# A change to a kernel

A Trainium2 kernel in raw Bass. Each change is traced through the code before it is run; then its result is given, and at the end why.

## The inputs

From the reference program:

~~~python
D_MODEL = 1024
BATCH = 1
SEQ = 2048
DEPTH = 1
D_MIX = D_MODEL
DN_WIDTH = D_MIX // 2
DN_HEADS = 4
DN_HEAD_DIM = DN_WIDTH // DN_HEADS
DN_CONV = 4
DN_CHUNK = 64
CF_WIDTH = D_MIX - DN_WIDTH
CF_KERNEL = 31
IN_COLS = 4 * DN_WIDTH + 2 * DN_HEADS + 2 * CF_WIDTH
N_GROUPS = 8
EXPERTS_PER_GROUP = 8
N_EXPERTS = N_GROUPS * EXPERTS_PER_GROUP
TOP_K = 2
D_EXPERT = D_MODEL // 2
MOE_BLOCK = 128
EPS = 1e-6
N_MOD = 6
kernel_name = "hybrid_deltanet_conformer_hmoe_block"
F32 = jnp.float32
_drawn_inputs = setup_inputs
def setup_inputs(seed: int = 0) -> dict:
    key = jax.random.key(seed)
    ks = jax.random.split(key, 32)
    L, D = DEPTH, D_MODEL
    nrm = lambda k, shape, s: jax.random.normal(k, shape, F32) * s
    gain = lambda k, shape: 1.0 + 0.02 * jax.random.normal(k, shape, F32)
    dt = jnp.exp(jax.random.uniform(ks[7], (L, DN_HEADS), F32) * (math.log(0.1) - math.log(1e-3)) + math.log(1e-3))
    return {
        "x": nrm(ks[0], (BATCH, SEQ, D), 1.0),
        "c": nrm(ks[1], (BATCH, D), 1.0),
        "w_ada": nrm(ks[2], (L, D, N_MOD * D), 0.5 * D ** -0.5),
        "b_ada": nrm(ks[3], (L, N_MOD * D), 0.02),
        "norm_pre_mix": gain(ks[4], (L, D)),
        "norm_post_mix": gain(ks[5], (L, D)),
        "w_in": nrm(ks[6], (L, D, IN_COLS), D ** -0.5),
        "dn_conv_w": nrm(ks[8], (L, DN_CONV, 3 * DN_WIDTH), DN_CONV ** -0.5),
        "dn_a_log": jnp.log(jax.random.uniform(ks[9], (L, DN_HEADS), F32, 1.0, 16.0)),
        "dn_dt_bias": dt + jnp.log(-jnp.expm1(-dt)),
        "dn_norm_w": gain(ks[10], (L, DN_HEAD_DIM)),
        "cf_pw1_b": nrm(ks[11], (L, 2 * CF_WIDTH), 0.02),
        "cf_dw_w": nrm(ks[12], (L, CF_KERNEL, CF_WIDTH), CF_KERNEL ** -0.5),
        "cf_dw_b": nrm(ks[13], (L, CF_WIDTH), 0.02),
        "cf_ln_w": gain(ks[14], (L, CF_WIDTH)),
        "cf_ln_b": nrm(ks[15], (L, CF_WIDTH), 0.02),
        "w_out": nrm(ks[16], (L, D_MIX, D), D_MIX ** -0.5),
        "norm_pre_ffn": gain(ks[17], (L, D)),
        "norm_post_ffn": gain(ks[18], (L, D)),
        "w_router_group": nrm(ks[19], (L, D, N_GROUPS), D ** -0.5),
        "b_router_group": nrm(ks[20], (L, N_GROUPS), 0.01),
        "w_router_expert": nrm(ks[21], (L, D, N_EXPERTS), D ** -0.5),
        "b_router_expert": nrm(ks[22], (L, N_EXPERTS), 0.01),
        "w_gate": nrm(ks[23], (L, N_EXPERTS, D, D_EXPERT), D ** -0.5),
        "w_up": nrm(ks[24], (L, N_EXPERTS, D, D_EXPERT), D ** -0.5),
        "w_down": nrm(ks[25], (L, N_EXPERTS, D_EXPERT, D), D_EXPERT ** -0.5),
    }
def setup_inputs(seed=0):
    import zlib
    import numpy as np
    out = dict(_drawn_inputs(seed))
    spreads = {}
    factors = {'cf_ln_b': 2.693, 'norm_post_ffn': 8.0, 'b_router_expert': 2.887}
    for name, (base, spread) in spreads.items():
        noise = np.random.default_rng([zlib.crc32(name.encode()), seed]).standard_normal(out[name].shape)
        drawn = base * np.exp(spread * noise) if base else spread * noise
        out[name] = __import__('jax').numpy.asarray(drawn.astype(out[name].dtype))
    for name, factor in factors.items():
        out[name] = (out[name] * factor).astype(out[name].dtype)
    return out
~~~

## The kernel

This version passes the check below. Parts that the changes do not touch are left out, as marked.

~~~python
import itertools
from contextlib import ExitStack
import numpy as np
import concourse.bass as bass
from concourse import mybir
from concourse.alu_op_type import AluOpType as ALU
P = 128
SEQ, D = 2048, 1024
NCH = SEQ // P
KD = D // P
HEADS, HD = 4, 128
DNW = HEADS * HD
# ... lines 13 to 23 left out
DE = 512
KE = DE // P
EPS = 1e-6
ROOT_D = float(D) ** 0.5
HB = P // 2
PAIRS = NE // 2
GROUPS, EACH = 11, 4
FULL = 9
LONG, SHORT = 2 * GROUPS, EACH * GROUPS
POS = LONG + SHORT
SHORTS = [j for j in range(SHORT) if j < EACH * FULL or j % EACH != EACH - 1]
QB = P // 4
STEPS = 2 * SEQ // HB + GROUPS + len(SHORTS) - GROUPS
I_START = POS
I_SHORT = I_START + LONG + 1
I_STEP = I_SHORT + SHORT
I_COLS = I_STEP + STEPS + 1
# ... lines 41 to 43 left out
ADA = 6 * D // 512
ADA_FIRST = 4
ADA_EARLY = ADA - 2
PT = 32
# ... lines 48 to 53 stand in the diff
SLOT = 3 * KD * DE
FORCED = float(1 << 18)
FIRST_RANK, LAST_RANK = GROUPS, NE - 1
F32, BF16, I32, U32 = mybir.dt.float32, mybir.dt.bfloat16, mybir.dt.int32, mybir.dt.uint32
# ... lines 58 to 64 left out
CH_LNW, CH_LNB = CH_DWB + CFG, CH_DWB + 2 * CFG
CH_COLS = CH_DWB + 3 * CFG
C_ID, C_UI, C_US, C_LS, C_ONE, C_LV = 0, 1, 2, 3, 4, 5
# ... lines 68 to 80 left out
    seen, at = {}, {}
    for h, half in BLOCKS:
        way = (side_at(src, h, half), side_at(dst, h, half))
        at[h, half] = (way[0], seen.get(way, 0))
# ... lines 85 to 94 left out
def build_mixer(nc, t, r, dram):
    sems = []
    with ExitStack() as own:
        def sb(name, shape, dt=F32):
            return own.enter_context(nc.sbuf_tensor(name, shape, dt))
        def sem(name):
            sems.append(nc.alloc_semaphore(name))
            return sems[-1]
# ... lines 103 to 114 left out
        x1 = sb("x1", [P, D])
# ... lines 116 to 154 left out
        def ps(name, shape):
            return own.enter_context(nc.psum_tensor(name, shape, F32))
# ... lines 157 to 168 left out
        (x_loaded, x_ss, x_var, x_rstd, xn_ready, xnT_ps, hT_ready) = map(sem, (
            "x_loaded", "x_ss", "x_var", "x_rstd", "xn_ready", "xnT_ps", "hT_ready"))
        (cfa_ps, cfb_ps, q_ps, k_ps, v_ps, z_ps) = map(sem, (
            "cfa_ps", "cfb_ps", "q_ps", "k_ps", "v_ps", "z_ps"))
        (cfa_evac, cfb_evac, q_evac, k_evac, v_evac, z_evac) = map(sem, (
            "cfa_evac", "cfb_evac", "q_evac", "k_evac", "v_evac", "z_evac"))
        halo_dn, halo_cf, glu_done, cf_tap, dn_tap, z_ready = map(sem, (
            "halo_dn", "halo_cf", "glu_done", "cf_tap", "dn_tap", "z_ready"))
        (ba_biased, ba_neg, ba_exp, ba_ln, beta_den, softplus, g_ready, gU_ready, dec_ps, gates_ps,
         dec_exp, gates_exp, EU_masked, EU_ready) = map(sem, (
            "ba_biased", "ba_neg", "ba_exp", "ba_ln", "beta_den", "softplus", "g_ready", "gU_ready",
            "dec_ps", "gates_ps", "dec_exp", "gates_exp", "EU_masked", "EU_ready"))
        (qkv_act, qk_sq, kr_ps, vr_ps, ssq_ps, ssn_ready, ssk_ready, ssk_eps, k_copied, kdec_ready,
         k_scale, sqk_ready, vs_ready, kk_ps, attn_ps, KT_ready, attnT_ready) = map(sem, (
            "qkv_act", "qk_sq", "k_rows_ps", "v_rows_ps", "ssq_ps", "ssn_ready", "ssk_ready", "ssk_eps",
            "k_copied", "kdec_ready", "k_scale", "sqk_ready", "vs_ready", "kk_ps", "attn_ps", "KT_ready", "attnT_ready"))
        (strict_ready, g0_ready, v0_ready, d0_ps, d0_ready, el_ps, v_ready, dn_ready, p6_ps, p6_ready, n6_ps,
         m_ready) = map(sem, (
            "strict_ready", "g0_ready_", "v0_ready", "d0_ps", "d0_ready", "elimination_ps", "v_ready_", "dn_ready",
            "p6_ps", "p6_ready", "n6_ps", "m_ready"))
        (kS_ps, eS_ready, x_ready, oS_ps, vn_ps, vn_ready, oa_ps, dS_ps, S_decayed, S_ready, o_step, o_ss, o_rs,
         o_gated, oT_ps, oT_ready) = map(sem, (
            "kS_ps", "eS_ready", "xv_ready", "oS_ps", "vn_ps", "vn_ready", "oa_ps", "dS_ps", "S_decayed", "S_ready",
            "o_step", "o_ss", "o_rs", "o_gated", "oT_ps", "oT_ready"))
        csum_half, csum_ready, vsum_half, vsum_ready = map(sem, (
            "channel_sum_half", "channel_sum", "square_sum_half", "square_sum"))
        (mean_ps, xc_ready, xc_sq, var_ps, lnr_var, lnr_ready, lnd_ready, lnr_ps, cfn_ready, cf_ready) = map(sem, (
            "mean_ps", "xc_ready", "xc_sq", "var_ps", "lnr_var", "lnr_ready", "lnd_ready", "lnr_ps", "cfn_ready",
            "cf_ready"))
        (xr_loaded, mix_ps, mix_ss, mix_var, mix_rstd, mix_normed, x1_ready, x1_ss, x1_var, x1_rstd,
         h2n_ready, x1_out, h2n_out, h2T_ps, h2T_ready, lg_ps, lg_ready, lg_out, o_den, consts_set) = map(sem, (
            "xr_loaded", "mix_ps", "mix_ss", "mix_var", "mix_rstd", "mix_normed", "x1_ready", "x1_ss",
            "x1_var", "x1_rstd", "h2n_ready", "x1_out", "h2n_out", "h2T_ps", "h2T_ready", "lg_ps",
            "lg_ready", "lg_out", "o_den", "consts_set"))
        inverse_step = sem("inverse_step")
        choice_step, early_in = sem("choice_step"), sem("early_logits_in")
        params_in, rows_in, late_in, bias_in, vector_once, tensor_once, scalar_once = map(sem, (
            "params_in", "rows_in", "late_params_in", "bias_in", "vector_once", "tensor_once", "scalar_once"))
        ONCE = {name: (signal, n + 1) for signal, names in (
            (vector_once, ("bias_cleared", "selc_set", "masks_placed", "masks_set", "adab_set", "params_set", "scale1_0", "scale1_1",
                           "scale2_0", "scale2_1", "early_tot", "picked", "first_ready", "h2T_late")),
            (tensor_once, ("adab_ps", "early_ps", "picked_ps")), (scalar_once, ("c_silu", "decay_exp")))
            for n, name in enumerate(names)}
        wa_in = [sem(f"w_ada_in{n}") for n in range(ADA_FIRST)]
        win_in = [sem(f"w_in_in{n}") for n in range(6)]
        wout_in = [sem("w_out_in0"), sem("w_out_in1")]
        ada_ps, part_read, sum_ps, sum_read, g2_out = map(sem, (
            "ada_ps", "ada_part_read", "ada_sum_ps", "ada_sum_read", "g2_out"))
        ident = t.cst[:, C_ID, :]
# ... lines 218 to 222 left out
        x1d = dram["x1"].rearrange("(n p) d -> n p d", p=P)
# ... lines 224 to 234 left out
        def _(sp):
# ... lines 236 to 238 left out
            def load_xr(i):
# ... lines 240 to 242 left out
                sp.dma_start(x1[:], chunk(xd, i)).then_inc(xr_loaded, 16)
            def stores(i):
                sp.wait_ge(x1_ready, i + 1)
                sp.dma_start(chunk(x1d, i), x1[:]).then_inc(x1_out, 16)
# ... lines 247 to 263 left out
            for n, (first, last) in enumerate(WIN_PARTS):
# ... lines 265 to 269 left out
                sp.dma_start(t.win[:, :, first:last], dram["w_in"][:, :, first:last]).then_inc(win_in[n], 16)
# ... lines 271 to 296 left out
            sp.dma_start(t.ids0, dram["ids"]).then_inc(early_in, 16)
# ... lines 298 to 310 left out
        def _(pe):
# ... lines 312 to 442 left out
            def first_transposes(i):
                pe.wait_ge(g0_ready, i + 1)
                pe.sem_inc(inverse_step, 1)
# ... lines 446 to 733 left out
        def _(act):
# ... lines 735 to 738 left out
            def front_hT(j, first=0, last=KD):
                act.wait_ge(xnT_ps, j + 1)
                act.wait_ge(z_ps, j)
                for k in range(first, last):
                    ins = act.activation(hT[:, k, :], pj[1 - k // 4][:, k % 4, :], ACT.Identity, bias=t.B1[:, k:k + 1],
                                         scale=t.A1[:, k:k + 1])
# ... lines 745 to 807 left out
            def ln_act(i, first=0, last=CFG, routed=None):
                act.wait_ge(cfn_ready, i + 1)
                act.wait_ge(lg_ps, i if routed is None else routed)
                for g in range(first, last):
                    ins = act.activation(mixT[:, HEADS + g, :], xc[:, g, :], ACT.Silu,
                                         bias=t.chp[:, CH_LNB + g:CH_LNB + g + 1],
                                         scale=t.chp[:, CH_LNW + g:CH_LNW + g + 1])
# ... lines 815 to 833 left out
            def last_p_evac(i):
                act.wait_ge(p6_ps, i + 1)
                act.wait_ge(n6_ps, i)
                act.activation(P6[rows(1), :, :], b5[rows(1), 0:2, :].rearrange("p a (b c) -> p (a b) c", b=2),
                               ACT.Copy, scale=-1.0).then_inc(p6_ready, 1)
# ... lines 839 to 850 left out
            def x1_squares(i):
                act.wait_ge(x1_ready, i + 1)
                act.activation(junk[:], x1[:], ACT.Square, accum_out=ss2).then_inc(x1_ss, 1)
            def h2(i, first=0, last=KD):
                act.wait_ge(h2T_ps, i + 1)
                for k in range(first, last):
                    ins = act.activation(mixT[:, k, :], wideT[:, k, :], ACT.Identity, bias=t.B2[:, k:k + 1],
                                         scale=t.A2[:, k:k + 1])
                if last == KD:
                    ins.then_inc(h2T_ready, 1)
            def h2_half(i):
                act.wait_ge(h2T_ps, i + 1)
                for k in range(KD // 2):
                    ins = act.activation(mixT[:, k, :], wideT[:, k, :], ACT.Identity, bias=t.B2[:, k:k + 1],
                                         scale=t.A2[:, k:k + 1])
                ins.then_inc(h2T_ready, 1)
            def h2_aside(i, first, last):
# ... lines 868 to 870 left out
                for k in range(first, last):
                    ins = act.activation(glut_zn[:, k, :], pj[k // 4][:, k % 4, :], ACT.Identity, bias=t.B2[:, k:k + 1],
                                         scale=t.A2[:, k:k + 1])
# ... lines 874 to 999 left out
            front_gates(0)
            front_hT(1)
            ada_evac(5)
            front_decays(0)
            turn(0, False, True, True)
            act.wait_ge(sum_read, ADA_EARLY)
            with act.Fori(1, NCH - 2) as i:
                turn(i, True, True, True)
            turn(NCH - 2, True, True, False)
            last_turn(NCH - 1)
        @block.gpsimd
        def _(pool):
            def rsqrt_row(src, mid, dst, after, var, done, j):
                pool.wait_ge(after, j + 1)
                pool.tensor_tensor(mid, src, eps_d, ALU.add).then_inc(var, 1)
                pool.wait_ge(var, j + 1)
# ... lines 1016 to 1076 left out
            def ln_rstd(i):
# ... lines 1078 to 1081 left out
                pool.tensor_tensor(lnd, ident, lnr[:].to_broadcast([P, P]), ALU.mult).then_inc(lnd_ready, 1)
# ... lines 1083 to 1148 left out
        def _(dve):
# ... lines 1150 to 1303 left out
            def h2(i):
# ... lines 1305 to 1400 left out
            def pick_first():
# ... lines 1402 to 1407 left out
                dve.tensor_scalar(first_at[0:NE, :], first_pick[0:NE, :], first_rank[0:NE, :], None, ALU.is_equal).then_inc(vector_once, 1)
            def place_first():
                dve.wait_ge(*ONCE["picked_ps"])
                dve.wait_ge(*ONCE["picked"])
                dve.tensor_copy(r.first[:], e_ids).then_inc(vector_once, 1)
# ... lines 1413 to 1453 left out
            LATE, FIRST_LATE, LAST_LATE = 27, 20, 30
# ... lines 1455 to 1457 left out
            dve.tensor_reduce(selc[:], ident[:, 0:P:PT], AXX, ALU.add).then_inc(vector_once, 1)
# ... lines 1459 to 1513 left out
def load_long(eng, r, dram, m, expert, u):
    dst = r.longdn[u][:] if m == 2 else r.longgu[u][:, m * KD:(m + 1) * KD, :]
    eng.dma_start(dst.rearrange("p k f -> p (k f)"), weights_of(dram, m, expert)).then_inc(r.long_in[m][u], 16)
# ... lines 1517 to 1523 left out
def routing_programs(r, t, dram):
    def sem(name):
        return t.ctx.enter_context(t.nc.semaphore(name))
# ... lines 1527 to 1543 left out
    ge, eq, ohg, sel, oh1, oh2, ew, gs, tot, W = c.ge, c.eq, c.ohg, c.sel, c.oh1, c.oh2, c.ew, c.gs, c.tot, c.W
# ... lines 1545 to 1556 left out
    dk2, rowf, stepf, idf = (in_slot(2, NCH) for _ in range(4))
# ... lines 1558 to 1566 left out
    step, shifted, gexp, need_e2, e2, m_ready, rank_ps, perm_ready, order_ps, diag_ready, base_ps = map(
        sem, ("route_step", "group_shifted", "group_exp", "gap_ready", "gap_exp", "choices_ready",
              "rank_ps", "perm_ready", "order_ps", "diag_ready", "base_ps"))
    where_ready, row_made, step_pool, step_dve, table_ps, rankers_set = map(sem, (
        "where_ready", "row_made", "step_made_pool", "step_made_dve", "table_ps", "rankers_set"))
    info_ready, ready = sem("info_ready"), sem("route_ready")
    begun_ready, short_ps = sem("begun_ready"), sem("short_ps")
    setup_set, counts_bf, sums_step, sums_ready = map(sem, ("setup_set", "counts_in_bf16", "sums_step", "sums_ready"))
# ... lines 1575 to 1581 left out
    away = in_slot(len(turns_act), STEPS + 2)
    negid = in_slot(2, NCH)
    step_away, step_act, negid_set = sem("steps_away_made"), sem("step_made_act"), sem("minus_id_set")
    def route_sync(sp):
        sp.wait_ge(info_ready, 1)
        short = short_expert(sp, r, 1)
        for m in range(3):
            sp.wait_ge(r.short_in[m], 16)
# ... lines 1590 to 1595 stand in the diff
        pool.memset(rank_at[:], -1.0)
        for row, (narrow, half, wide) in ((widths, (QB, HB, P - QB)), (recips, (128.0, 64.0, 128.0 / 3)), (least, (1.0, 1.0, 1.0)),
                                          (lane_of, (AT_WIDTH, 2 * AT_WIDTH, 3 * AT_WIDTH + AT_ROW))):
            long, short = in_groups(row)
            pool.memset(long[:, :, 0], float(wide))
            pool.memset(long[:, :, 1], float(half) + (2.0 * AT_ROW if row is lane_of else 0.0))
            pool.memset(short[:, :, 0], float(narrow))
            pool.memset(short[:, 0:FULL, 1:], float(half))
            pool.memset(short[:, FULL:, 1:EACH - 1], float(half))
            pool.memset(short[:, FULL:, EACH - 1], 0.0 if row is least else float(half))
# ... lines 1606 to 1608 left out
        pool.memset(lanes[:, FULL:, EACH - 1], -float(AT_STEP)).then_inc(setup_set, 1)
# ... lines 1610 to 1617 left out
        pool.memset(r.xg[:], 0.0).then_inc(r.cleared, 1)
# ... lines 1619 to 1625 left out
        pool.wait_ge(ready, 1)
        pool.wait_ge(r.cleared, 1)
        pool.indirect_dma_start(out=r.xg[:], out_offset=None, in_=dram["h2"],
                                in_offset=bass.IndirectOffsetOnAxis(ap=r.tok[:, 0:1], axis=0),
                                bounds_check=SEQ - 1, oob_is_err=False).then_inc(r.x_in, 16)
    def route_scalar(act):
# ... lines 1632 to 1637 left out
        for a, places in enumerate(ACT_AT):
            own_turns = [(a * len(places) + m, PIECE * a + n) for m, n in enumerate(places)]
            for m, n in own_turns:
                act.activation(away[:, m, :], srow[:], ACT.Abs, bias=stepf[:, n // NCH, n % NCH:n % NCH + 1],
                               scale=-1.0).then_inc(step_away, 1)
            for m, n in own_turns:
                act.wait_ge(step_away, m + 1)
                act.activation(stepoh[:, n, :], away[:, m, :], ACT.Relu, bias=idf[:, n // NCH, n % NCH:n % NCH + 1],
                               scale=negid[:, n // NCH, n % NCH:n % NCH + 1]).then_inc(step_act, 1)
    def route_tensor(pe):
# ... lines 1648 to 1657 left out
        for half in range(2):
# ... lines 1659 to 1664 left out
        pe.matmul(ip[0:1, POS:POS + STEPS + 1], begun[:], t.cst[:, C_ID, 0:STEPS + 1], start=True, stop=True).then_inc(short_ps, 1)
# ... lines 1666 to 1669 left out
        for n in range(2 * NCH):
# ... lines 1671 to 1673 left out
            if n in turns_pool:
                pe.wait_ge(step_pool, turns_pool.index(n) + 1)
            elif n in turns_act:
                pe.wait_ge(step_act, turns_act.index(n) + 1)
            else:
                pe.wait_ge(step_dve, turns_dve.index(n) + 1)
# ... lines 1680 to 1683 left out
    def route_vector(dve):
        count = [0]
        def then(ins):
            count[0] += 1
            ins.then_inc(step, 1)
            dve.wait_ge(step, count[0])
# ... lines 1690 to 1712 left out
        dve.tensor_scalar(perm[0:NE, :], rank_at[0:NE, :], rankcol[0:NE, :], None,
                          ALU.is_equal).then_inc(perm_ready, 1)
        dve.wait_ge(order_ps, 1)
        dve.wait_ge(perm_ready, 1)
        dve.tensor_copy(r.info[0:1, 0:POS], ip[0:1, 0:POS]).then_inc(info_ready, 1)
# ... lines 1718 to 1741 left out
        dve.tensor_copy(r.info[0:1, I_START:I_SHORT], starts[0:1, :]).then_inc(info_ready, 1)
        dve.tensor_copy(r.info[0:1, I_SHORT:I_STEP], from_one[0:1, LONG:]).then_inc(info_ready, 1)
# ... lines 1744 to 1748 left out
        dve.tensor_scalar(r.info[0:1, I_STEP:I_STEP + STEPS + 1], ip[0:1, POS:POS + STEPS + 1], -1.0, None, ALU.add).then_inc(info_ready, 1)
# ... lines 1750 to 1773 left out
        dve.scalar_tensor_tensor(rowf[:], done_rows, float(QB), ranki[:], ALU.mult, ALU.add).then_inc(where_ready, 1)
        dve.wait_ge(where_ready, 1)
        rows_of = rowf[:].rearrange("p k t -> p (k t)")
        def row_onehots(first):
            dve.tensor_tensor(rowoh[:, first:first + PIECE, :], over_heads(rowio[:], PIECE),
                              over_cols(rows_of[:, first:first + PIECE], P), ALU.is_equal).then_inc(row_made, 1)
# ... lines 1780 to 1783 left out
        for first in range(0, 2 * NCH, PIECE):
            row_onehots(first)
            for n in turns_dve:
                if first <= n < first + PIECE:
# ... lines 1788 to 1792 left out
        then(dve.reciprocal(r.wts[:, :, 0], gs))
        then(dve.tensor_tensor(r.wts[:, :, 1], r.wts[:, :, 0], ew, ALU.mult))
        dve.wait_ge(info_ready, 4)
        dve.wait_ge(table_ps, 1)
        then(dve.tensor_scalar(free[:], tb[:, 0:STEPS + 2], 0.0, float(FREE_ROW + 1), ALU.is_equal, ALU.mult))
        then(dve.scalar_tensor_tensor(r.ids[:].bitcast(I32), tb[:, 0:STEPS + 2], -1.0, free[:], ALU.add, ALU.add))
# ... lines 1799 to 1807 stand in the diff
            return own.enter_context(nc.sbuf_tensor(name, shape, dt))
        def sem(name):
            return t.ctx.enter_context(nc.semaphore(name))
        xg, xT = r.xg, t.scratch[:, 0:D].rearrange("p (k c) -> p k c", k=KD)
        y, hs = t.scratch[:, D:2 * D], t.scratch[:, 2 * D:2 * D + DE]
        hT = t.scratch[:, 2 * D + DE:2 * D + 2 * DE].rearrange("p (k c) -> p k c", k=KE)
        gcol, scol = r.gcol, sb("scatter_rows", [P, 1], U32)
        gu_ps, x_ps, y_ps = (own.enter_context(nc.psum_tensor(n, [P, 2, DE], F32)) for n in ("gate_up_ps", "xT_ps", "y_ps"))
# ... lines 1816 to 1818 left out
        hp = own.enter_context(nc.psum_tensor("hidT_ps", [P, KE, P], F32))
        yp = [y_ps[:, n, :] for n in range(2)]
        moe_ps = [gu_ps, x_ps, y_ps]
        cleared, gcol_set, x_in = r.cleared, r.gcol_set, r.x_in
        (scol_set, y_out, xT_ps, xT_ready, gate_done, up_done, silu_done, hid_ready,
         hidT_done, hidT_ready, y0_done, y1_done, y0_ready, y1_ready) = map(sem, (
            "scatter_rows_set", "y_out", "xT_done", "xT_ready", "gate_done",
            "up_done", "silu_done", "hid_ready", "hidT_done", "hidT_ready", "y0_done", "y1_done", "y0_ready",
# ... lines 1827 to 1832 stand in the diff
        junk2 = xT[:].rearrange("p k c -> p (k c)")
# ... lines 1834 to 1849 stand in the diff
        x1d = dram["x1"].rearrange("(n p) d -> p n d", p=P)
        od = dram["out"].rearrange("o (n p) d -> (o n) p d", p=P)
        ident = t.cst[:, C_ID, :]
        SIDES = ((slice(0, QB), (slice(QB, HB), slice(HB, HB + QB), slice(HB + QB, P))), (slice(0, HB), (slice(HB, P),)))
        def start_of(eng, a):
            return eng.value_load(r.info[0:1, bass.ds(a + I_START, 1)], min_val=0, max_val=STEPS)
        def end_of(eng, a):
# ... lines 1857 to 1863 stand in the diff
            route_sync(sp)
            freed = (gate_done, up_done, y1_done)
            def behind(n, following, next_short, v, a=None, u=None):
                end = sp.value_load(r.info[0:1, bass.ds(following + I_SHORT, 1)], min_val=1, max_val=STEPS)
                short = short_expert(sp, r, next_short)
                if a is not None:
                    last, long = end_of(sp, a), long_expert(sp, r, a + 2)
                for m in range(3):
                    sp.wait_ge(r.short_in[m], 16 * (n + 2))
                    sp.wait_ge(freed[m], end)
                    if a is not None:
                        sp.wait_ge(freed[m], last)
# ... lines 1876 to 1881 left out
            with sp.Fori(0, FULL - 1) as g:
# ... lines 1883 to 1886 left out
            for n in range(EACH * (FULL - 1), len(SHORTS) - 2):
                g, e = divmod(SHORTS[n], EACH)
                u = 0 if e == 0 else 1 if SHORTS[n + 1] // EACH > g else None
                if u is not None and 2 * g + u + 2 < LONG:
# ... lines 1891 to 1915 stand in the diff
            route_gpsimd(pool)
            info_known(pool)
            steps = steps_of(pool)
            def gather(s):
                pool.wait_ge(x_in, 16 * s)
                pool.wait_ge(xT_ps, 2 * s)
                pool.tensor_copy(gcol[:], r.tok[:, bass.ds(s, 1)]).then_inc(gcol_set, 1)
                pool.wait_ge(gcol_set, s)
                pool.wait_ge(cleared, 1)
                pool.indirect_dma_start(out=xg[:], out_offset=None, in_=dram["h2"],
                                        in_offset=bass.IndirectOffsetOnAxis(ap=gcol[:], axis=0),
                                        bounds_check=s + (SEQ - 1), oob_is_err=False).then_inc(x_in, 16)
            def scatter(s):
                pool.wait_ge(y_out, 16 * s)
                pool.tensor_copy(scol[:], r.ids[:, bass.ds(s, 1)]).then_inc(scol_set, 1)
                pool.wait_ge(scol_set, s + 1)
                pool.wait_ge(y0_ready, s + 1)
                pool.wait_ge(y1_ready, s + 1)
                pool.wait_ge(cleared, 1)
# ... lines 1935 to 1944 stand in the diff
            pool.wait_ge(y_out, 16 * steps)
            pool.wait_ge(hp_set, 1)
            for n in range(NCH):
                c = slice(n, n + 1)
# ... lines 1949 to 1951 left out
                pool.tensor_tensor(crs[:, c], cvar[:, c], hp2[:, 0:1], ALU.pow).then_inc(rs_done, 1)
        @block.tensor
        def _(pe):
            def x_transposes(s, half):
                if half == 0:
                    pe.wait_ge(x_in, 16 * (s + 1))
# ... lines 1958 to 1961 left out
                mm.then_inc(xT_ps, 1)
# ... lines 1963 to 2002 left out
            with pe.Fori(0, LONG // 2) as i:
                for u in range(2):
                    first, end = start_of(pe, 2 * i + u), end_of(pe, 2 * i + u)
# ... lines 2006 to 2016 left out
                        down(s, u, v, 0)
                        down(s, u, v, 1)
            for n in range(BUSY_LAST):
# ... lines 2020 to 2032 stand in the diff
        def _(act):
            def x_evac(s):
                act.wait_ge(xT_ps, 2 * (s + 1))
                act.wait_ge(up_done, s)
                for k in range(KD):
                    ins = act.activation(xT[:, k, :], xp[k // 4][:, k % 4, :], ACT.Identity,
                                         bias=t.B2[:, k:k + 1], scale=t.A2[:, k:k + 1])
                ins.then_inc(xT_ready, 1)
            def x_evac_first():
                act.wait_ge(xT_ps, 1)
                for k in range(KD // 2):
                    ins = act.activation(xT[:, k, :], xp[0][:, k, :], ACT.Identity, bias=t.B2[:, k:k + 1], scale=t.A2[:, k:k + 1])
# ... lines 2045 to 2049 left out
            def hid_evac(s):
                act.wait_ge(hidT_done, s + 1)
                act.wait_ge(y1_done, s)
                for k in range(0, KE, 2):
                    act.copy(hT[:, k:k + 2, :], hp[:, k:k + 2, :]).then_inc(hidT_ready, 1)
            def steps_of_expert(i, u):
                with act.Fori(start_of(act, 2 * i + u), end_of(act, 2 * i + u)) as s:
# ... lines 2057 to 2059 left out
            route_scalar(act)
            info_known(act)
            x_evac_first()
            with act.Fori(0, LONG // 2) as i:
                for u in range(2):
                    steps_of_expert(i, u)
            for u in range(2):
                for m in range(3):
# ... lines 2068 to 2079 stand in the diff
                if n in ON_PE:
                    a = ON_PE.index(n)
                    act.wait_ge(moe, a + 1)
# ... lines 2083 to 2089 stand in the diff
                if n in ON_PE and a + 4 < len(ON_PE):
                    weigh(a + 4)
                if n + 2 in IN_ROWS:
                    weigh_row(IN_ROWS.index(n + 2))
        @block.vector
        def _(dve):
            route_vector(dve)
            dve.wait_ge(xT_ps, 2)
# ... lines 2098 to 2102 left out
            steps = steps_of(dve)
            with dve.Fori(0, steps) as s:
# ... lines 2105 to 2107 left out
                for half in range(2):
                    dve.wait_ge(y_done[half], s + 1)
                    dve.wait_ge(y_out, 16 * s)
                    dve.tensor_copy(y[:, half * 512:(half + 1) * 512], yp[half]).then_inc(y_ready[half], 1)
# ... lines 2112 to 2126 stand in the diff
                if n + 1 < NCH:
                    gate_moe(n + 1)
                if n + 2 in IN_ROWS:
# ... lines 2130 to 2137 stand in the diff
def row_tiles(scratch, *sizes):
    ends = list(itertools.accumulate(sizes))
    assert ends[-1] <= EARLY * NR
    return [scratch[:, end - n:end] for n, end in zip(sizes, ends)]
def choice_tiles(scratch):
    at = [0]
    def part(*shape):
        size = 1
        for n in shape:
# ... lines 2147 to 2157 left out
    c.ge, c.eq, c.ohg, c.sel, c.oh1, c.oh2, c.sel2 = (part(NCH, NG) for _ in range(7))
    c.gm, c.gs, c.m1, c.m2, c.ix, c.ew = (part(NCH) for _ in range(6))
    c.io8, c.tot, c.wts = part(2, NG), part(NE), part(NCH, 2)
    c.ids, c.tok = part(STEPS + 2), part(STEPS + 2)
# ... lines 2162 to 2168 left out
def choose_group(dve, then, c, at, shifted=None):
# ... lines 2170 to 2180 left out
def choose_experts(dve, then, c, at, gap_ready=None):
# ... lines 2182 to 2193 left out
def build(nc, dram):
    with ExitStack() as ctx:
        def sb(where, name, shape, dt=F32):
            return where.enter_context(nc.sbuf_tensor(name, shape, dt))
        t, r = Tiles(), Tiles()
        t.ctx, t.nc = ctx, nc
# ... lines 2200 to 2206 left out
        r.first = sb(ctx, "first_experts", [1, 2], I32)
        r.long_in = [[ctx.enter_context(nc.semaphore(f"long_{n}0"))] for n in ("gate", "up", "down")]
        r.short_in = [ctx.enter_context(nc.semaphore(f"short_{n}")) for n in ("gate", "up", "down")]
# ... lines 2210 to 2214 left out
        with ExitStack() as mix:
# ... lines 2216 to 2221 left out
            t.rbias = sb(mix, "rbias", [P, NR])
            t.wr = sb(mix, "wr", [P, KD, NR])
            t.win = t.home[:, 0:WIN_COLS].rearrange("p (k c) -> p k c", k=KD)
            t.wout = t.home[:, WIN_COLS:WIN_COLS + WOUT_COLS].rearrange("p (k c) -> p k c", k=KD)
# ... lines 2226 to 2232 stand in the diff
        with ExitStack() as wts:
            r.xg, r.gcol = sb(wts, "xg", [P, D]), sb(wts, "gather_rows", [P, 1], U32)
            r.slot1, r.G2 = sb(wts, "long1", [P, SLOT]), sb(wts, "G2", [P, D])
            r.longgu.append(r.slot1[:, 0:2 * KD * DE].rearrange("p (k f) -> p k f", f=DE))
            r.longdn.append(r.slot1[:, 2 * KD * DE:SLOT].rearrange("p (k f) -> p k f", f=D))
            build_experts_and_combine(nc, r, t, dram)
def _constants():
# ... lines 2240 to 2242 left out
    cst = np.stack(mats, axis=1).astype(np.float32)
# ... lines 2244 to 2249 left out
    tok = np.arange(NCH)[None, :] * P + np.arange(P)[:, None]
    ids = np.stack([2 * tok, 2 * tok + 1], axis=2).astype(np.int32)
    return {"cst": cst, "io8": io8, "iop": iop, "ids": ids, "rkc": rkc}
def kernel(**inputs):
# ... lines 2254 to 2273 left out
    arrays, dram = {}, {}
    for n, v in feeds.items():
        v = np.ascontiguousarray(v)
        arrays[f"in_{n}_dram"] = v
        dram[n] = nc.dram_tensor(f"in_{n}_dram", v.shape, mybir.dt.from_np(v.dtype), kind="ExternalInput").ap()
    for n, shape, dt in (("x1", (SEQ, D), F32), ("h2", (SEQ, D), F32), ("y", (2 * SEQ, D), F32),
                         ("lg", (NCH, P, NR), F32), ("g2", (1, D), F32), ("table", (P * (STEPS + 2), 1), U32)):
        dram[n] = nc.dram_tensor(f"{n}_dram", shape, dt, kind=SCRATCH).ap()
    dram["out"] = nc.dram_tensor("out_0_dram", (1, SEQ, D), F32, kind="ExternalOutput").ap()
# ... lines 2283 to 2285 left out
~~~

## The check

Each version is built for the chip and then run in the instruction-level simulator with its race detector on. The run must end, and the outputs must be finite and agree with the reference within bounds. A version can fail by a data race, a semaphore race, a deadlock, NaN or inf, wrong values, a read of memory that it has not written, or a refusal by the build. The simulator fills memory that was never written with NaN and refuses most reads of bytes that still belong to an earlier tile. The race detector takes semaphore waits and drains, with what follows from them, as order. Queue order serves between TensorE's matmuls and transposes, except in the row-tile case below; on another engine it does not order a compute instruction's write after an earlier compute instruction's read, whatever the distance. It also counts as data races, when nothing orders them, two engines on one PSUM bank and 32-partition quadrant, reads included; two matmuls from different row tiles of one tiling mode into one bank and quadrant; and two Pool instructions in which different Q7 cores both read or both write the same 16 partitions, the cores being counted from each operand's start partition. A wait on an engine's compute instruction covers its earlier compute instructions. Most reads of SBUF or PSUM bytes last written under another tensor's name are refused, padding included.

## Change 1, to the kernel above

~~~diff
--- before.py
+++ after.py
@@ -48,6 +48,7 @@
 RANK_BITS, STEP_BITS, WIDTH_BITS = 11, 7, 2
 AT_STEP, AT_WIDTH, AT_ROW = 1 << RANK_BITS, 1 << (RANK_BITS + STEP_BITS), 1 << (RANK_BITS + STEP_BITS + WIDTH_BITS)
 FREE_ROW = 1 << 14
+LATE = 4
 BUSY_TABLE, BUSY_FIRST, BUSY_ROWS, BUSY_LAST = 10, 7, 1, 10
 SCRATCH = "Internal"
 WIN_COLS, WOUT_COLS, LATE_COLS = KD * IN_COLS, KD * D, 2 * QKVG * P + KD * P
@@ -1590,6 +1591,7 @@
             load_short(sp, r, dram, m, short, 1)
         sp.wait_ge(info_ready, 4)
         sp.wait_ge(r.x_in, 16)
+        sp.wait_ge(ready, 2)
     def route_gpsimd(pool):
         pool.memset(starts[:, 0:1], 0.0)
         pool.memset(srow[:, 0:1], 0.0)
@@ -1799,9 +1801,17 @@
         dve.tensor_scalar(r.tok[:].bitcast(I32), r.ids[:].bitcast(I32), 1, None,
                           ALU.logical_shift_right).then_inc(ready, 1)
         dve.wait_ge(ready, 1)
+        in_last = t.c.eq.rearrange("p t g -> p (t g)")[:, 0:2 * LATE].rearrange("p (k t) -> p k t", k=2)
+        late_rows = slice(NCH - LATE, NCH)
+        dve.tensor_scalar(r.info[0:1, I_COLS:I_COLS + 1], starts[0:1, LONG:LONG + 1], -1.0, None, ALU.add)
+        then(dve.tensor_scalar(in_last, stepf[:, :, late_rows], 1.0, starts[:, LONG:LONG + 1], ALU.add, ALU.is_equal))
+        then(dve.scalar_tensor_tensor(in_last, rowf[:, :, late_rows], -float(FREE_ROW), in_last, ALU.add, ALU.mult))
+        dve.tensor_scalar(r.last_row[:].bitcast(I32), in_last, float(FREE_ROW), None, ALU.add).then_inc(ready, 1)
     def info_known(eng):
         eng.wait_ge(info_ready, 4)
-    return route_sync, route_gpsimd, route_scalar, route_tensor, route_vector, info_known
+    def last_rows_known(eng):
+        eng.wait_ge(ready, 2)
+    return route_sync, route_gpsimd, route_scalar, route_tensor, route_vector, info_known, last_rows_known
 def build_experts_and_combine(nc, r, t, dram):
     with ExitStack() as own:
         def sb(name, shape, dt=F32):
@@ -1827,6 +1837,7 @@
             "y1_ready"))
         y_done, y_ready = (y0_done, y1_done), (y0_ready, y1_ready)
         G2, hp2 = r.G2, sb("half_pow2", [P, 2])
+        r.last_row = sb("last_step_row", [P, 2, LATE], U32)
         css, cvar, crs = (sb(n, [P, NCH]) for n in ("css", "cvar", "crs"))
         diags = [[ap[:, n:n + P] for n in range(k, k + 2 * P, P)] for ap in (hs[:], hT[:].rearrange("p k c -> p (k c)"))
                  for k in (0, 2 * P)]
@@ -1834,16 +1845,20 @@
         spare = [r.longgu[1][:], r.longdn[1][:], r.shortgu[:, 1], r.shortdn[:, 1], r.shortgu[:, 0]]
         yy = [flat[:, n:n + 2 * D].rearrange("p (k d) -> p k d", k=2)
               for flat in (ap.rearrange("p k f -> p (k f)") for ap in spare) for n in range(0, flat.shape[1], 2 * D)]
-        npf = yy[-1][:, 0, :]
+        LATE_BLOCKS = list(range(NCH - LATE, NCH))
+        ORDER = LATE_BLOCKS + list(range(NCH - LATE))
+        y_landed = [48 if n in LATE_BLOCKS else 16 for n in range(NCH)]
         x1_homes = [ap.rearrange("p k f -> p (k f)").rearrange("p (n d) -> p n d", d=D)
                     for ap in (r.longgu[0][:], r.longdn[0][:], r.shortdn[:, 0])]
         x1 = [home[:, n, :] for home in x1_homes for n in range(home.shape[1])]
+        npf = x1[ORDER[-1]]
         g2_in, g2_scaled, hp_set, x1_in, diag_set, moe, ss_done, var_done, rs_done, scaled, added, stored = map(sem, (
             "g2_in", "g2_scaled", "half_pow_set", "x1_in", "diag_set", "moe_ready", "c_ss", "c_var", "c_rstd",
             "c_scaled", "c_added", "c_stored"))
         first_half = sem("first_xT_half")
         y_in = [sem(f"cy_in{n}") for n in range(NCH)]
         weighted, summed = sem("row_weighted"), sem("rows_summed")
+        y_kept, none_set = sem("last_step_kept"), sem("last_columns_set")
         IN_ROWS = [n for n in range(NCH) if n % 5 == 3]
         ON_PE = [n for n in range(NCH) if n not in IN_ROWS]
         yd = dram["y"].rearrange("(n p k) d -> n p k d", p=P, k=2)
@@ -1857,7 +1872,9 @@
             return eng.value_load(r.info[0:1, bass.ds(a + (I_START + 1), 1)], min_val=1, max_val=STEPS)
         def steps_of(eng):
             return eng.value_load(r.info[0:1, I_START + LONG:I_START + LONG + 1], min_val=LONG, max_val=STEPS)
-        route_sync, route_gpsimd, route_scalar, route_tensor, route_vector, info_known = routing_programs(r, t, dram)
+        def last_step(eng):
+            return eng.value_load(r.info[0:1, I_COLS:I_COLS + 1], min_val=LONG - 1, max_val=STEPS)
+        route_sync, route_gpsimd, route_scalar, route_tensor, route_vector, info_known, last_rows_known = routing_programs(r, t, dram)
         block = own.enter_context(nc.Block())
         @block.sync
         def _(sp):
@@ -1891,25 +1908,29 @@
                     behind(n, SHORTS[n + 1], SHORTS[n + 2], n % 2, 2 * g + u, u)
                 else:
                     behind(n, SHORTS[n + 1], SHORTS[n + 2], n % 2)
-            def load_x1(n, first):
-                sp.dma_start(x1_homes[n], x1d[:, first:first + x1_homes[n].shape[1], :]).then_inc(x1_in, 16)
+            def load_x1(n, first, many):
+                sp.dma_start(x1_homes[n][:, 0:many, :], x1d[:, first:first + many, :]).then_inc(x1_in, 16)
             sp.wait_ge(y1_done, end_of(sp, LONG - 2))
-            load_x1(0, 0)
-            load_x1(1, KD)
-            sp.wait_ge(y1_done, sp.value_load(r.info[0:1, I_SHORT + SHORTS[-1]:I_SHORT + SHORTS[-1] + 1], min_val=1, max_val=STEPS))
-            load_x1(2, KD + KE)
+            load_x1(0, 0, KD)
+            load_x1(1, KD, KE - 1)
             sp.dma_start(G2[:], dram["g2"].to_broadcast([P, D])).then_inc(g2_in, 16)
             sp.dma_start(npf, dram["rows"][:, R_NPF:R_NPF + D].to_broadcast([P, D])).then_inc(g2_in, 16)
+            sp.wait_ge(y1_done, sp.value_load(r.info[0:1, I_SHORT + SHORTS[-1]:I_SHORT + SHORTS[-1] + 1], min_val=1, max_val=STEPS))
+            load_x1(2, KD + KE, KE)
+            sp.wait_ge(y_out, 16 * last_step(sp))
+            for n in LATE_BLOCKS:
+                sp.dma_start(yy[n], yd[n]).then_inc(y_in[n], 16)
             for m in range(3):
                 sp.wait_ge(r.short_in[m], 16 * len(SHORTS))
             sp.wait_ge(y_out, 16 * steps_of(sp))
-            for n in range(NCH):
-                if n == NCH - 1:
+            for n in ORDER[LATE:]:
+                if n == ORDER[-1]:
                     sp.wait_ge(g2_scaled, 1)
+                    sp.dma_start(x1[n], x1d[:, n, :]).then_inc(x1_in, 16)
                 sp.dma_start(yy[n], yd[n]).then_inc(y_in[n], 16)
             for n in range(NCH):
                 sp.wait_ge(added, n + 1)
-                sp.dma_start(od[n], yy[n][:, 0, :]).then_inc(stored, 16)
+                sp.dma_start(od[ORDER[n]], yy[ORDER[n]][:, 0, :]).then_inc(stored, 16)
             sp.wait_ge(stored, 16 * NCH)
         @block.gpsimd
         def _(pool):
@@ -1935,10 +1956,41 @@
                 pool.indirect_dma_start(out=dram["y"], out_offset=bass.IndirectOffsetOnAxis(ap=scol[:], axis=0),
                                         in_=y[:], in_offset=None,
                                         bounds_check=s + (2 * SEQ - 1), oob_is_err=False).then_inc(y_out, 16)
+            def gather_none():
+                pool.wait_ge(x_in, 16 * (steps + 1))
+                pool.wait_ge(xT_ps, 2 * (steps + 1))
+                pool.tensor_copy(gcol[:], r.tok[:, STEPS + 1:STEPS + 2]).then_inc(none_set, 1)
+                pool.wait_ge(none_set, 1)
+                pool.indirect_dma_start(out=xg[:], out_offset=None, in_=dram["h2"],
+                                        in_offset=bass.IndirectOffsetOnAxis(ap=gcol[:], axis=0),
+                                        bounds_check=SEQ - 1, oob_is_err=False).then_inc(x_in, 16)
+            def scatter_last():
+                pool.wait_ge(y_out, 16 * last)
+                pool.wait_ge(y0_ready, steps)
+                pool.wait_ge(y1_ready, steps)
+                pool.tensor_copy(scol[:], r.ids[:, bass.ds(last, 1)]).then_inc(none_set, 1)
+                pool.wait_ge(none_set, 2)
+                pool.indirect_dma_start(out=dram["y"][0:2 * (SEQ - LATE * P)], out_offset=bass.IndirectOffsetOnAxis(ap=scol[:], axis=0),
+                                        in_=y[:], in_offset=None,
+                                        bounds_check=2 * (SEQ - LATE * P) - 1, oob_is_err=False).then_inc(y_out, 16)
+            def last_rows(n):
+                pool.wait_ge(y_in[n], 16)
+                for k in range(2):
+                    pool.indirect_dma_start(out=yy[n][:, k, :], out_offset=None, in_=dram["h2"],
+                                            in_offset=bass.IndirectOffsetOnAxis(
+                                                ap=r.last_row[:, k, n - LATE_BLOCKS[0]:n - LATE_BLOCKS[0] + 1], axis=0),
+                                            bounds_check=P - 1, oob_is_err=False).then_inc(y_in[n], 16)
             gather(1)
-            with pool.Fori(0, steps) as s:
+            last_rows_known(pool)
+            last = last_step(pool)
+            with pool.Fori(0, last) as s:
                 gather(s + 2)
                 scatter(s)
+            gather_none()
+            scatter_last()
+            pool.wait_ge(y_kept, 16)
+            for n in LATE_BLOCKS:
+                last_rows(n)
             pool.memset(hp2[:, 0:1], -0.5)
             pool.memset(hp2[:, 1:2], D * EPS).then_inc(hp_set, 1)
             pool.wait_ge(x_in, 16 * (steps + 2))
@@ -2020,13 +2072,14 @@
                 pe.matmul(hp[:].rearrange("p k c -> p (k c)"), ident, t.cst[:, C_UI:C_UI + 4, :], start=True, stop=True)
             pe.wait_ge(xT_ready, steps_of(pe) + 1)
             for a, n in enumerate(ON_PE):
+                at = ORDER[n]
                 pe.wait_ge(diag_set, 2 * (a + 1))
-                pe.wait_ge(y_in[n], 16)
+                pe.wait_ge(y_in[at], y_landed[at])
                 if a > 2:
                     pe.wait_ge(scaled, ON_PE[a - 3] + 1)
                 for half in range(2):
                     for k in range(2):
-                        mm = pe.matmul(moe_ps[a % 3][:, half, :], diags[a % 4][k], yy[n][:, k, half * 512:(half + 1) * 512],
+                        mm = pe.matmul(moe_ps[a % 3][:, half, :], diags[a % 4][k], yy[at][:, k, half * 512:(half + 1) * 512],
                                        start=(k == 0), stop=(k == 1))
                 mm.then_inc(moe, 1)
         @block.scalar
@@ -2068,12 +2121,17 @@
                     act.wait_ge(r.long_in[m][u], 16 * (LONG // 2))
             def weigh(a):
                 for k in range(2):
-                    act.activation(diags[a % 4][k], ident, ACT.Identity, scale=r.wts[:, ON_PE[a], k:k + 1]).then_inc(diag_set, 1)
+                    act.activation(diags[a % 4][k], ident, ACT.Identity, scale=r.wts[:, ORDER[ON_PE[a]], k:k + 1]).then_inc(diag_set, 1)
             def weigh_row(b):
-                n = IN_ROWS[b]
-                act.wait_ge(y_in[n], 16)
+                n = ORDER[IN_ROWS[b]]
+                act.wait_ge(y_in[n], y_landed[n])
                 act.activation(yy[n][:, 0, :], yy[n][:, 0, :], ACT.Identity, scale=r.wts[:, n, 0:1]).then_inc(weighted, 1)
-            act.wait_ge(y1_done, steps_of(act))
+            steps = steps_of(act)
+            act.wait_ge(x_in, 16 * (steps + 2))
+            act.wait_ge(y0_ready, steps)
+            act.wait_ge(y1_ready, steps)
+            act.dma_start(dram["h2"][0:P], y[:]).then_inc(y_kept, 16)
+            act.wait_ge(y1_done, steps)
             for a in range(4):
                 weigh(a)
             for n in range(NCH):
@@ -2083,7 +2141,7 @@
                     total = moe_ps[a % 3][:].rearrange("p k c -> p (k c)")
                 else:
                     act.wait_ge(summed, IN_ROWS.index(n) + 1)
-                    total = yy[n][:, 0, :]
+                    total = yy[ORDER[n]][:, 0, :]
                 if n > 0:
                     act.wait_ge(ss_done, n)
                 act.activation(junk2, total, ACT.Square, accum_out=css[:, n:n + 1]).then_inc(ss_done, 1)
@@ -2112,15 +2170,15 @@
             dve.wait_ge(g2_in, 32)
             dve.scalar_tensor_tensor(G2[:], G2[:], ROOT_D, npf, ALU.mult, ALU.mult).then_inc(g2_scaled, 1)
             def sum_rows(b):
-                n = IN_ROWS[b]
+                n = ORDER[IN_ROWS[b]]
                 dve.wait_ge(weighted, b + 1)
-                dve.wait_ge(y_in[n], 16)
+                dve.wait_ge(y_in[n], y_landed[n])
                 dve.scalar_tensor_tensor(yy[n][:, 0, :], yy[n][:, 1, :], r.wts[:, n, 1:2], yy[n][:, 0, :], ALU.mult,
                                          ALU.add).then_inc(summed, 1)
             def gate_moe(n):
                 dve.wait_ge(ss_done, n + 1)
-                total = moe_ps[ON_PE.index(n) % 3][:].rearrange("p k c -> p (k c)") if n in ON_PE else yy[n][:, 0, :]
-                dve.tensor_tensor(yy[n][:, 1, :], total, G2[:], ALU.mult).then_inc(scaled, 1)
+                total = moe_ps[ON_PE.index(n) % 3][:].rearrange("p k c -> p (k c)") if n in ON_PE else yy[ORDER[n]][:, 0, :]
+                dve.tensor_tensor(yy[ORDER[n]][:, 1, :], total, G2[:], ALU.mult).then_inc(scaled, 1)
             dve.wait_ge(g2_scaled, 1)
             gate_moe(0)
             for n in range(NCH):
@@ -2130,8 +2188,9 @@
                     sum_rows(IN_ROWS.index(n + 2))
                 dve.wait_ge(scaled, n + 1)
                 dve.wait_ge(rs_done, n + 1)
-                dve.wait_ge(x1_in, 48)
-                dve.scalar_tensor_tensor(yy[n][:, 0, :], yy[n][:, 1, :], crs[:, n:n + 1], x1[n], ALU.mult,
+                dve.wait_ge(x1_in, 48 if n < NCH - 1 else 64)
+                out = yy[ORDER[n]]
+                dve.scalar_tensor_tensor(out[:, 0, :], out[:, 1, :], crs[:, n:n + 1], x1[ORDER[n]], ALU.mult,
                                          ALU.add).then_inc(added, 1)
 class Tiles:
     pass
@@ -2226,7 +2285,7 @@
             t.late = t.home[:, WIN_COLS + WOUT_COLS:].rearrange("p (g c) -> p g c", c=P)
             build_mixer(nc, t, r, dram)
         r.ids, r.tok, r.wts = t.c.ids.bitcast(U32), t.c.tok.bitcast(U32), t.c.wts
-        r.info = sb(ctx, "info", [1, I_COLS], I32)
+        r.info = sb(ctx, "info", [1, I_COLS + 1], I32)
         for n, signals in zip(("gate", "up", "down"), r.long_in):
             signals.append(ctx.enter_context(nc.semaphore(f"long_{n}1")))
         r.cleared, r.gcol_set, r.x_in = (ctx.enter_context(nc.semaphore(n)) for n in ("xg_cleared", "gather_rows_set", "x_in"))
~~~

### Trace

1. The diff, hunk by hunk.
 - `LATE = 4` is added at module level.
 - `route_sync` adds `sp.wait_ge(ready, 2)`.
 - `route_vector` adds four VectorE instructions on `in_last` (in `t.c.eq`), `r.info[..., I_COLS]` and `r.last_row`, with `ready` going to 2.
 - The combine set-up adds `r.last_row`, `LATE_BLOCKS`, `ORDER` and `y_landed`, moves `npf` into `x1[ORDER[-1]]`, and adds `y_kept` and `none_set`.
 - SP gets shorter `load_x1` calls, earlier G2 and norm loads, early loads of blocks 12..15, and a fourth load on `x1_in`.
 - Pool gets `gather_none`, `scatter_last` and `last_rows`.
 - PE, ACT and DVE index blocks through `ORDER`; ACT copies `y` into `h2[0:P]`; DVE waits for 48 or 64 on `x1_in`.
 - `r.info` grows by one column.

2. Routing values. `r.info[0:1, I_COLS]` gets `starts[LONG] - 1`, that is, steps - 1. This instruction has no increment. Two `then(...)` waits on later DVE instructions and the `ready` increment follow it, and a wait on an engine's compute instruction covers its earlier compute instructions. Pool reads the column after `last_rows_known`, and SP after `ready` 2. The column exists, since `r.info` has `I_COLS + 1`. Closed.

3. `last_row`. Is the value right? `in_last` is 1 where stepf + 1 equals the step count. The next instruction gives (row - 16384) * in_last, and adding 16384 leaves either the row or 16384. With `bounds_check=P - 1`, 16384 is skipped. The shapes are [P,2,4] throughout, and the read-modify-write pairs have `then` waits between them. `rowf` and `stepf` are read after `ready` 1; if they lie in slot 1, the added SP wait for `ready` 2 holds back the weight loads over them. The `in_slot` body is left out, so that home is not confirmed. Nothing printed conflicts.

4. Pool loop, with last = steps - 1. Trip 0 does `gather(2)` and `scatter(0)`. Trip last - 1 does `gather(steps)` and `scatter(steps-2)`. Then `gather_none` waits `x_in` 16*(steps+1), covering gathers 0..steps, and `xT_ps` 2*(steps+1), the numbers that `gather(steps+1)` would have used. It uses `r.tok` column `STEPS + 1`, which no step reaches, so its rows are 16384 >> 1 = 8192, above 2047. `x_in` ends at 16*(steps+2), as the later wait expects. `gcol` is free because its previous DMA has landed.

5. `scatter_last` waits `y_out` 16*last and both `y_ready` counts, writes `scol`, and waits `none_set` 2. It names only `dram["y"][0:3072]` with bound 3071, which is both choices of tokens below 1536. `y_out` ends at 16*steps. Rows of blocks 12..15 are skipped here. SP's early loads of `yd[12..15]` touch rows 3072 and up, disjoint from this scatter, and follow the wait for scatters 0..last-1. No race on DRAM y.

6. A second question on those loads: late rows whose choice lies in the last step have not been written in `dram["y"]` when `yy[n] <- yd[n]` runs. The DMA carries fill bytes into `yy[n]`. `last_rows(n)` waits `y_in[n]` 16 and overwrites exactly those rows from `h2[0:P]`; compute engines wait `y_landed` = 48. So no arithmetic meets them. Whether the simulator objects to a plain copy of unwritten DRAM rows is not settled by the code; this stays a possible failure.

7. `y` to `h2[0:P]`. ACT waits `x_in` 16*(steps+2), so every gather from `h2` has landed, then both `y_ready` counts, and then copies. Pool waits `y_kept` 16 before `last_rows`. `scatter_last` reads `y` at the same time, read against read. No cycle appears: ACT's last `x_evac` precedes its wait, and `gather_none` needs only transposes that PE already makes in the last step.

8. `y_in` for late blocks: 16 from SP; Pool waits for it; then two gathers of 16; readers wait 48, the full total. No intermediate wait sits between the two gathers. Closed.

9. Homes. Late blocks 12..15 use `yy[12..15]`, which is `shortgu[:, 0]`. `SHORTS` has 36 + 6 = 42 entries, so the last (index 41) uses slot 1. SP's `y1_done` wait at `SHORTS[-1]` frees slot 0 before these loads. `npf` is `x1[11]`, the last row of `r.longdn[0]`; `load_x1(1, KD, KE - 1)` fills blocks 8..10 only, so it leaves `npf` alone. Long slot 0 is free after `end_of(sp, LONG - 2)`. `x1[11]` is overwritten only after `g2_scaled` 1, when `npf` has been read. Memory order holds.

10. Order of positions. `ON_PE`, `IN_ROWS`, `css`, `scaled` and `added` count positions; `yy`, `wts`, `x1`, `y_in` and `od` take `ORDER[...]`. Position 3 is block 15, read by `weigh_row` and `sum_rows` after 48. Position 15 is block 11. The mapping agrees in PE, ACT, DVE and SP.

11. `x1_in`. It now has four DMA increments from SP:
 - `load_x1(0, 0, KD)`, `load_x1(1, KD, KE - 1)` and `load_x1(2, KD + KE, KE)`, 16 each;
 - `sp.dma_start(x1[n], x1d[:, n, :]).then_inc(x1_in, 16)` for n = 11.

 DVE has `dve.wait_ge(x1_in, 48 if n < NCH - 1 else 64)`. With only the first three loads, 48 was the total and unambiguous. Can the fourth now contribute to 48?

12. The waits between the third and fourth loads on SP are `y_out` 16*last, `short_in`, `y_out` 16*steps and `g2_scaled` 1. None concerns `x1_in`. `g2_scaled` comes from a DVE instruction that waits `g2_in` 32, the G2 and norm loads; DVE's first printed `x1_in` wait comes after it. So the fourth load may be issued while load 2 is in flight. Does one SP queue order them? The Trainium skill's DMA page says that completion is not FIFO per issuing engine, and that two DMAs in flight sharing one semaphore let a lower wait pass through the later DMA's early increments.

13. By numbers: loads 0 and 1 give 32, the fourth gives 16, and 48 is met with load 2 unfinished. Load 2 fills `x1[12..15]`, exactly what DVE adds at positions 0..3. So the 48 wait neither names the three loads nor orders DVE's read of `x1[12]` behind load 2. The same kernel elsewhere waits before issuing again on a shared semaphore: `sp.wait_ge(r.short_in[m], 16 * (n + 2))` in `behind`, `x_in` in `gather`, `y_out` in `scatter`. The 64 wait at the last position is unambiguous.

14. Weighing. The structural finding is the 48 wait on `x1_in`, which different increments can meet; it depends on missing order, whatever the actual timing. The data race on `x1[12..15]` is its consequence. The copy of unwritten rows in step 6 comes earlier in time but is only a possible objection, since the rows are replaced before use. Values are otherwise right. The forecast is a semaphore race on `x1_in`.

Verdict before the run: it fails with a semaphore race (chance of passing: 18 in 100).

### Result

The version produced NaN or inf.

~~~text
NonfiniteError: y_dram has 4096 nan elements, 1.5625%
~~~

## Trying a fix

Step 6 left this open: 4096 elements are four rows of D = 1024, and 1.5625% of one [128, 2, 1024] load of `yd[n]`. The last step's rows need finite placeholders first. Steps 11 to 13's `x1_in` concern also gets a wait at 48.

~~~diff
--- before.py
+++ after.py
@@ -1927,4 +1927,5 @@
                 if n == ORDER[-1]:
                     sp.wait_ge(g2_scaled, 1)
+                    sp.wait_ge(x1_in, 48)
                     sp.dma_start(x1[n], x1d[:, n, :]).then_inc(x1_in, 16)
                 sp.dma_start(yy[n], yd[n]).then_inc(y_in[n], 16)
@@ -1961,5 +1962,5 @@
                 pool.wait_ge(xT_ps, 2 * (steps + 1))
                 pool.tensor_copy(gcol[:], r.tok[:, STEPS + 1:STEPS + 2]).then_inc(none_set, 1)
-                pool.wait_ge(none_set, 1)
+                pool.wait_ge(none_set, 2)
                 pool.indirect_dma_start(out=xg[:], out_offset=None, in_=dram["h2"],
                                         in_offset=bass.IndirectOffsetOnAxis(ap=gcol[:], axis=0),
@@ -1970,5 +1971,5 @@
                 pool.wait_ge(y1_ready, steps)
                 pool.tensor_copy(scol[:], r.ids[:, bass.ds(last, 1)]).then_inc(none_set, 1)
-                pool.wait_ge(none_set, 2)
+                pool.wait_ge(none_set, 3)
                 pool.indirect_dma_start(out=dram["y"][0:2 * (SEQ - LATE * P)], out_offset=bass.IndirectOffsetOnAxis(ap=scol[:], axis=0),
                                         in_=y[:], in_offset=None,
@@ -1981,7 +1982,14 @@
                                                 ap=r.last_row[:, k, n - LATE_BLOCKS[0]:n - LATE_BLOCKS[0] + 1], axis=0),
                                             bounds_check=P - 1, oob_is_err=False).then_inc(y_in[n], 16)
-            gather(1)
             last_rows_known(pool)
             last = last_step(pool)
+            pool.wait_ge(x_in, 16)
+            pool.tensor_copy(scol[:], r.ids[:, bass.ds(last, 1)]).then_inc(none_set, 1)
+            pool.wait_ge(none_set, 1)
+            pool.indirect_dma_start(out=dram["y"], out_offset=bass.IndirectOffsetOnAxis(ap=scol[:], axis=0),
+                                    in_=xg[:], in_offset=None,
+                                    bounds_check=2 * SEQ - 1, oob_is_err=False).then_inc(y_kept, 16)
+            pool.wait_ge(y_kept, 16)
+            gather(1)
             with pool.Fori(0, last) as s:
                 gather(s + 2)
@@ -1989,5 +1997,5 @@
             gather_none()
             scatter_last()
-            pool.wait_ge(y_kept, 16)
+            pool.wait_ge(y_kept, 32)
             for n in LATE_BLOCKS:
                 last_rows(n)
~~~

The placeholder scatter writes every row of the last step from finite `xg` and lands before `gather(1)` or any real scatter, so the early loads meet written bytes. `none_set` now counts 1, 2, 3 and `y_kept` 16, 32; ACT's increment follows Pool's first wait through `x_in`. The wait for 48 orders the fourth `x1_in` load. No semaphore or tile is added. The remaining risk is a fault in the late gathers that the NaN hid. Chance of passing: 77 in 100.

The patched version stopped with an error in the simulator.

~~~text
RuntimeError: Attempt to update semaphore #157 last_step_kept but it's being used by a software dma
~~~

### A second try, on top of the first

The first try's cause is not refuted: the NaN no longer appears, since the run now stops on semaphore #157, `last_step_kept`, which is `y_kept`. The patch fell short by its own reuse of that semaphore. Pool's placeholder `indirect_dma_start`, a software DMA, took it first, and ACT's `act.dma_start(dram["h2"][0:P], y[:]).then_inc(y_kept, 16)`, a hardware one, then tried to update it. The placeholder scatter needs its own semaphore, and `y_kept` goes back to 16. The mix also stands in `y_in[n]` of the late blocks: SP adds 16, then Pool's gathers add 32. The Trainium skill's DMA page asks for a dedicated semaphore that is 0 at its first DMA use, so those gathers get their own as well; Pool's wait for `y_in[n]` 16 precedes them, so 32 there covers SP's load too.

~~~diff
--- before.py
+++ after.py
@@ -1848,5 +1848,5 @@
         LATE_BLOCKS = list(range(NCH - LATE, NCH))
         ORDER = LATE_BLOCKS + list(range(NCH - LATE))
-        y_landed = [48 if n in LATE_BLOCKS else 16 for n in range(NCH)]
+        y_landed = [32 if n in LATE_BLOCKS else 16 for n in range(NCH)]
         x1_homes = [ap.rearrange("p k f -> p (k f)").rearrange("p (n d) -> p n d", d=D)
                     for ap in (r.longgu[0][:], r.longdn[0][:], r.shortdn[:, 0])]
@@ -1860,4 +1860,6 @@
         weighted, summed = sem("row_weighted"), sem("rows_summed")
         y_kept, none_set = sem("last_step_kept"), sem("last_columns_set")
+        y_filled = sem("last_step_filled")
+        y_whole = [sem(f"cy_whole{n}") if n in LATE_BLOCKS else y_in[n] for n in range(NCH)]
         IN_ROWS = [n for n in range(NCH) if n % 5 == 3]
         ON_PE = [n for n in range(NCH) if n not in IN_ROWS]
@@ -1981,5 +1983,5 @@
                                             in_offset=bass.IndirectOffsetOnAxis(
                                                 ap=r.last_row[:, k, n - LATE_BLOCKS[0]:n - LATE_BLOCKS[0] + 1], axis=0),
-                                            bounds_check=P - 1, oob_is_err=False).then_inc(y_in[n], 16)
+                                            bounds_check=P - 1, oob_is_err=False).then_inc(y_whole[n], 16)
             last_rows_known(pool)
             last = last_step(pool)
@@ -1989,6 +1991,6 @@
             pool.indirect_dma_start(out=dram["y"], out_offset=bass.IndirectOffsetOnAxis(ap=scol[:], axis=0),
                                     in_=xg[:], in_offset=None,
-                                    bounds_check=2 * SEQ - 1, oob_is_err=False).then_inc(y_kept, 16)
-            pool.wait_ge(y_kept, 16)
+                                    bounds_check=2 * SEQ - 1, oob_is_err=False).then_inc(y_filled, 16)
+            pool.wait_ge(y_filled, 16)
             gather(1)
             with pool.Fori(0, last) as s:
@@ -1997,5 +1999,5 @@
             gather_none()
             scatter_last()
-            pool.wait_ge(y_kept, 32)
+            pool.wait_ge(y_kept, 16)
             for n in LATE_BLOCKS:
                 last_rows(n)
@@ -2083,5 +2085,5 @@
                 at = ORDER[n]
                 pe.wait_ge(diag_set, 2 * (a + 1))
-                pe.wait_ge(y_in[at], y_landed[at])
+                pe.wait_ge(y_whole[at], y_landed[at])
                 if a > 2:
                     pe.wait_ge(scaled, ON_PE[a - 3] + 1)
@@ -2133,5 +2135,5 @@
             def weigh_row(b):
                 n = ORDER[IN_ROWS[b]]
-                act.wait_ge(y_in[n], y_landed[n])
+                act.wait_ge(y_whole[n], y_landed[n])
                 act.activation(yy[n][:, 0, :], yy[n][:, 0, :], ACT.Identity, scale=r.wts[:, n, 0:1]).then_inc(weighted, 1)
             steps = steps_of(act)
@@ -2181,5 +2183,5 @@
                 n = ORDER[IN_ROWS[b]]
                 dve.wait_ge(weighted, b + 1)
-                dve.wait_ge(y_in[n], y_landed[n])
+                dve.wait_ge(y_whole[n], y_landed[n])
                 dve.scalar_tensor_tensor(yy[n][:, 0, :], yy[n][:, 1, :], r.wts[:, n, 1:2], yy[n][:, 0, :], ALU.mult,
                                          ALU.add).then_inc(summed, 1)
~~~

Each semaphore touched now has one kind of producer: `y_filled` and the late `y_whole` only Pool's software DMAs, `y_kept` and `y_in` only hardware DMAs. The counts are 16 for the placeholder, 16 for the copy and 32 for each late block; early blocks keep 16. Five semaphores are added, and the message numbers `y_kept` 157, so 256 should hold them. A fault in the late gathers or the combine may still have been hidden. Chance of passing: 79 in 100.

The patched version passed the check.

The pass confirms that the load accepts the late rows once placeholders are in them, and that `y_filled` removes the refused mix; the patched version was not run on a chip. No placeholder reaches the output, because `scatter_last` overwrites it in the rows below 3072 and `last_rows` replaces it in the late blocks, so this part of the patch only quiets the check. It puts `gather(1)` behind a scatter. Only late rows needed placeholders. Neither the `x1_in` wait nor the `y_whole` split was tested alone.

## Why change 1 failed

The deciding rule is the check's stated one: a version fails by a read of memory that it has not written. The simulator fills such memory with NaN, and the message counts those NaN elements in one load of `yd[n]`. Before the change, every `yd[n]` load stood behind all of the full scatters. By the code, this read would not harm a chip. The second message shows another rule of the simulator: a semaphore in use by a software DMA takes no update from a hardware one.

The trace in hindsight. Step 6 found the read and then left it: "is not settled by the code; this stays a possible failure". The check's own list of failures settles it, and a later replacement of the bytes does not undo the read. Step 14 ranked it below the `x1_in` wait.

Steps 12 to 14 made the 48 wait the deciding fault. No message names `x1_in`, and the patched version's added wait was not tested alone. Step 12 also missed indirect order: DVE's first add depends on the `yd[12]` load, issued after load 2. The Trainium skill says that a DMA's semaphore write lands after every earlier write from its engine; with all 16 engines in use, likely here with 128 partitions, load 2 has then landed. That is not run on a chip. Step 13 is right that the 48 wait by itself does not order the read, but step 14's data race on `x1[12..15]` is therefore too strong, and so is step 13's sum of 32 and a full 16 with load 2 unfinished.

To carry over. When a load of a scattered DRAM buffer is moved ahead of the last scatter, list the rows not yet written at that moment: this checker refuses a DMA that reads them, even if a later DMA replaces the copy before use.
